# A change to a kernel

A Trainium2 kernel in Tile. Each change is traced through the code before it is run; then its result is given, and at the end why.

## The inputs

From the reference program:

~~~python
D_MODEL = 1024
BATCH = 1
SEQ = 2048
DEPTH = 1
PLE_DIM = 256
ROPE_THETA = 10000.0
RMS_EPS = 1e-6
Q_BLOCK = 128
D_MIX = D_MODEL
DIFF_WIDTH = D_MIX // 2
DIFF_HEADS = 4
DIFF_HD = DIFF_WIDTH // (2 * DIFF_HEADS)
MLA_WIDTH = D_MIX - DIFF_WIDTH
MLA_HEADS = 8
MLA_NOPE = 64
MLA_ROPE = 32
MLA_V = MLA_WIDTH // MLA_HEADS
MLA_Q_LORA = 384
MLA_KV_LORA = 128
SPLIT_SIZES = (DIFF_WIDTH, DIFF_WIDTH, DIFF_WIDTH, DIFF_WIDTH,
               MLA_Q_LORA, MLA_KV_LORA, MLA_ROPE, MLA_WIDTH)
D_IN = sum(SPLIT_SIZES)
kernel_name = "hymba_diffattn_mla_parallel_heads"
_drawn_inputs = setup_inputs
def setup_inputs(seed: int = 0) -> dict:
    key = jax.random.key(seed)
    ks = jax.random.split(key, 16)
    nrm = jax.random.normal
    f32 = jnp.float32
    x = nrm(ks[0], (BATCH, SEQ, D_MODEL), f32)
    p = nrm(ks[1], (DEPTH, BATCH, SEQ, PLE_DIM), f32)
    offset = jax.random.randint(ks[2], (BATCH, 1), 0, 1024, dtype=jnp.int32)
    positions = (offset + jnp.arange(SEQ, dtype=jnp.int32)[None, :]).astype(jnp.int32)
    norm_g = 1.0 + 0.02 * nrm(ks[3], (DEPTH, D_MODEL), f32)
    w_in = nrm(ks[4], (DEPTH, D_MODEL, D_IN), f32) * D_MODEL ** -0.5
    diff_lambda = 0.1 * nrm(ks[5], (DEPTH, 4, DIFF_HD), f32)
    diff_subln_g = 1.0 + 0.02 * nrm(ks[6], (DEPTH, 2 * DIFF_HD), f32)
    mla_q_norm_g = 1.0 + 0.02 * nrm(ks[7], (DEPTH, MLA_Q_LORA), f32)
    w_uq = nrm(ks[8], (DEPTH, MLA_Q_LORA, MLA_HEADS * (MLA_NOPE + MLA_ROPE)), f32) * MLA_Q_LORA ** -0.5
    mla_kv_norm_g = 1.0 + 0.02 * nrm(ks[9], (DEPTH, MLA_KV_LORA), f32)
    w_ukv = nrm(ks[10], (DEPTH, MLA_KV_LORA, MLA_HEADS * (MLA_NOPE + MLA_V)), f32) * MLA_KV_LORA ** -0.5
    w_out = nrm(ks[11], (DEPTH, D_MIX, D_MODEL), f32) * D_MIX ** -0.5
    w_ple = nrm(ks[12], (DEPTH, PLE_DIM, D_MODEL), f32) * PLE_DIM ** -0.5
    w_ple_gate = nrm(ks[13], (DEPTH, D_MODEL, D_MODEL), f32) * D_MODEL ** -0.5
    final_norm_g = 1.0 + 0.02 * nrm(ks[14], (D_MODEL,), f32)
    return {"x": x, "p": p, "positions": positions, "norm_g": norm_g, "w_in": w_in,
            "diff_lambda": diff_lambda, "diff_subln_g": diff_subln_g,
            "mla_q_norm_g": mla_q_norm_g, "w_uq": w_uq, "mla_kv_norm_g": mla_kv_norm_g,
            "w_ukv": w_ukv, "w_out": w_out, "w_ple": w_ple, "w_ple_gate": w_ple_gate,
            "final_norm_g": final_norm_g}
def setup_inputs(seed=0):
    import zlib
    import numpy as np
    out = dict(_drawn_inputs(seed))
    spreads = {}
    factors = {'norm_g': 4.945,
     'diff_lambda': 3.1,
     'diff_subln_g': 8.0,
     'mla_q_norm_g': 8.0,
     'mla_kv_norm_g': 8.0,
     'final_norm_g': 2.873}
    for name, (base, spread) in spreads.items():
        noise = np.random.default_rng([zlib.crc32(name.encode()), seed]).standard_normal(out[name].shape)
        drawn = base * np.exp(spread * noise) if base else spread * noise
        out[name] = __import__('jax').numpy.asarray(drawn.astype(out[name].dtype))
    for name, factor in factors.items():
        out[name] = (out[name] * factor).astype(out[name].dtype)
    return out
~~~

## The kernel

This version passes the check below. Parts that the changes do not touch are left out, as marked.

~~~python
from contextlib import ExitStack
from functools import partial
import concourse.bass as bass
import concourse.tile as tile
from concourse import mybir
from concourse._compat import with_exitstack
F32 = mybir.dt.float32
F32R = mybir.dt.float32r
BF16 = mybir.dt.bfloat16
I32 = mybir.dt.int32
AF = mybir.ActivationFunctionType
ALU = mybir.AluOpType
AX = mybir.AxisListType
PSUM = bass.MemoryType.PSUM
DRAM = bass.MemoryType.DRAM
P = 128
S = 2048
D = 1024
KT = D // P
NB = S // P
NT = S // 512
# ... lines 22 to 34 left out
WN = 6
# ... lines 36 to 38 left out
LAG = 3
GAP = 2
DROP = 3
TAIL = 2
def merge(a, b):
    ta, tb = sum(c for c, _ in a) or 1, sum(c for c, _ in b) or 1
    i = j = 0
    fa = fb = 0.0
    while i < len(a) or j < len(b):
        if j >= len(b) or (i < len(a) and fa + a[i][0] / ta <= fb + b[j][0] / tb):
            fa += a[i][0] / ta
            a[i][1]()
            i += 1
        else:
            fb += b[j][0] / tb
            b[j][1]()
            j += 1
@with_exitstack
def tile_hymba(ctx, tc, a, out):
    nc = tc.nc
    V, A, G, T = nc.vector, nc.scalar, nc.gpsimd, nc.tensor
    dram = ctx.enter_context(tc.tile_pool(name="dram", bufs=1, space=DRAM))
# ... lines 61 to 64 left out
    gate_s = [scratch(f"gate_s{b}", [P, D]) for b in range(NB)]
    tab_s = [scratch(f"tab_s{t}", [2, P, 512]) for t in range(NT)]
    rr_s = scratch("rr_s", [NB, P])
# ... lines 68 to 70 left out
    v_s = [scratch(f"v_s{t}", [4, P, D]) for t in range(NT)]
    qr_s = [scratch(f"qr_s{t}", [2, 2, P, 512]) for t in range(NT)]
    zd_s = [scratch(f"zd_s{g}", [256, 512]) for g in range(NB // 2)]
    zm_s = [scratch(f"zm_s{t}", [512, 512]) for t in range(NT)]
    const = ctx.enter_context(tc.tile_pool(name="const", bufs=1))
    ident = const.tile([P, P], F32, name="ident")
    norm_g = const.tile([P, KT], F32, name="norm_g")
# ... lines 78 to 84 left out
    half = const.tile([P, NB], F32, name="half")
# ... lines 86 to 88 left out
    r_all = const.tile([P, NB], F32, name="r_all")
# ... lines 90 to 92 left out
        V.tensor_scalar(dst, ss, scalar1=1.0 / n, scalar2=EPS, op0=ALU.mult, op1=ALU.add)
        G.tensor_tensor(dst, dst, half[:, :w], op=ALU.pow)
    def split_ps(hi, lo, ps):
        A.copy(hi, ps)
        V.tensor_sub(lo, ps, hi.bitcast(F32))
    xpool = ctx.enter_context(tc.tile_pool(name="xpool", bufs=6))
    KV = {}
    def load_pair(pr):
        def keys(t):
            if t == 0:
                KV[pr] = [xpool.tile([P, 2, NT, 512], F32R, name="kall", tag="big") for _ in range(2)]
# ... lines 104 to 108 left out
        def vals(t):
            if t == 0:
                v = xpool.tile([P, NT, 4, 2, 130], F32R, name="vall", tag="vbig", bufs=2)
                KV[pr].append(v)
# ... lines 113 to 125 left out
    def load_q(pr, t, tiles=None):
        for e in range(2):
            if tiles is None:
                qh, ql = (home["sb"].tile([P, 512], F32R, name=f"Q{x}", tag=f"Q{x}{e}", bufs=QB) for x in "HL")
# ... lines 130 to 136 left out
    def prep(pr, t):
        box = {}
        def rmax(e, j, c):
            if (e, j, c) == (e, 0, 0):
                box[e] = home["sb"].tile([P, 4, 4], F32, name="mx", tag="mx", bufs=2)
            q = QH[pr, t, e][0:96, j * P:(j + 1) * P]
            w = 512 if c < t else (j + 1) * P
            pm = home["ps"].tile([P, 512], F32, name="pm", tag=home["tag"])
# ... lines 145 to 151 left out
        def row(e):
            m4 = box[e][:, :, 0]
            if t > 0:
                m4 = home["sb"].tile([P, 4], F32, name="m4", tag="m4", bufs=2)
                V.reduce_max(m4, box[e][:, :, :t + 1], axis=AX.X)
            pm = home["ps"].tile([P, 512], F32, name="pm4", tag=home["tag"])
            T.transpose(pm[:4, :P], m4, ident)
            mr = home["row"]([4, P], F32R, name="mr")
            A.mul(mr, pm[:4, :P], -1.0)
# ... lines 161 to 165 left out
    with ExitStack() as c1:
        first = c1.enter_context(ExitStack())
        raw = first.enter_context(tc.tile_pool(name="p1raw", bufs=3))
        tab = first.enter_context(tc.tile_pool(name="p1t", bufs=1))
        sm = first.enter_context(tc.tile_pool(name="p1s", bufs=1))
        trig = c1.enter_context(tc.tile_pool(name="p1c", bufs=1, side="right"))
        cosn = trig.tile([P, NB, 16], F32, name="cosn")
        sinn = trig.tile([P, NB, 16], F32, name="sinn")
        wpool = c1.enter_context(tc.tile_pool(name="p1w", bufs=10, side="right"))
        ev = c1.enter_context(tc.tile_pool(name="p1ev", bufs=7, side="right"))
        ps = c1.enter_context(tc.tile_pool(name="p1ps", bufs=5, space=PSUM))
        pst = c1.enter_context(tc.tile_pool(name="p1pst", bufs=3, space=PSUM))
# ... lines 178 to 180 left out
        def load_x(t, k):
            if k == 0:
                tg = dict(tag="big") if t < 3 else dict(tag="vbig", bufs=2)
                xh[t] = xpool.tile([P, KT, 512], F32R, name=f"xh{t}", **tg)
                xl[t] = xpool.tile([P, KT, 512], F32R, name=f"xl{t}", **tg)
            xr = (raw if t > 0 else ev).tile([P, 512], F32, name="xr", tag="raw" if t > 0 else "e")
            nc.sync.dma_start(out=xr, in_=a["xT"][k * P:(k + 1) * P, t * 512:(t + 1) * 512])
            A.mul(xh[t][:, k], xr, norm_g[:, k:k + 1])
            if k == 0:
                sq[t] = tab.tile([P, 512], F32, name="sq", tag="sq")
                A.activation(sq[t], xr, AF.Square)
            else:
                s1 = ev.tile([P, 512], F32, name="s1", tag="e")
                A.activation(s1, xr, AF.Square)
                G.tensor_add(sq[t], sq[t], s1)
            V.scalar_tensor_tensor(xl[t][:, k], xr, norm_g[:, k:k + 1], xh[t][:, k].bitcast(F32),
                                   op0=ALU.mult, op1=ALU.subtract)
        def load_w(c0, w, also=None):
            hs, ls_ = [], []
            for k in range(KT):
# ... lines 201 to 204 left out
                h = wpool.tile([P, 512], F32R, name="wh", tag="wh")
                l = wpool.tile([P, 512], F32R, name="wl", tag="wl")
                V.tensor_copy(h[:, :w], wr[:, :w])
                V.tensor_sub(l[:, :w], wr[:, :w], h[:, :w].bitcast(F32))
                hs.append(h)
                ls_.append(l)
            return hs, ls_
        def mm_s(b, wh, wl, w):
            t, o = b // 4, (b % 4) * P
            pt = ps.tile([P, 512], F32, name="ps")
            for k in range(KT):
                h, l = xh[t][:, k, o:o + P], xl[t][:, k, o:o + P]
                T.matmul(pt[:, :w], lhsT=h, rhs=wh[k][:, :w], start=(k == 0), stop=False)
                T.matmul(pt[:, :w], lhsT=h, rhs=wl[k][:, :w], start=False, stop=False)
                T.matmul(pt[:, :w], lhsT=l, rhs=wh[k][:, :w], start=False, stop=(k == KT - 1))
            return pt
        def norms(t):
            pn = pst.tile([P, 512], F32, name="pn", tag="tp")
# ... lines 223 to 225 left out
            rsqrt_mean(rt, pn[:, 0:4], D, 4)
        inv = sm.tile([P, 2], F32, name="inv", bufs=1)
        inv16 = sm.tile([P, 16], F32, name="inv16", bufs=1)
        pin = sm.tile([P, NB], I32, name="pin", bufs=1)
        pf = sm.tile([P, NB], F32, name="pf", bufs=1)
        def sincos(ang, cos, sin, shape):
# ... lines 232 to 239 left out
            A.activation(n, r, AF.Abs)
            A.activation(sin, r, AF.Sin)
            A.activation(cos, n, AF.Sin, scale=-1.0, bias=hpi)
        def tables():
# ... lines 244 to 248 left out
            nc.sync.dma_start(out=ld, in_=a["diff_lambda"].partition_broadcast(P))
# ... lines 250 to 253 left out
            A.activation(ls, ls, AF.Exp)
            V.tensor_sub(neglam, ls[:, 1:2], ls[:, 0:1])
            V.tensor_scalar_add(neglam, neglam, -LAM_INIT)
            rtp = pst.tile([P, 512], F32, name="rtp", tag="tp")
            T.transpose(rtp[:NB, :P], r_all, ident)
            rT = ev.tile([NB, P], F32, name="rT", tag="e")
            V.tensor_copy(rT, rtp[:NB, :P])
            nc.sync.dma_start(out=rr_s, in_=rT)
            nc.sync.dma_start(out=inv, in_=a["c_inv"])
            for c in range(S // 256):
                sl = slice(c * 256, (c + 1) * 256)
                pi = tab.tile([P, 256], I32, name="pi", tag="te", bufs=7)
                nc.sync.dma_start(out=pi, in_=a["pos_row"][sl].partition_broadcast(P))
                rb = tab.tile([P, 256], F32, name="rb", tag="te", bufs=7)
                nc.sync.dma_start(out=rb, in_=rr_s[2 * c:2 * c + 2, :].rearrange("b p -> (b p)").partition_broadcast(P))
# ... lines 269 to 276 left out
                o = slice(c % 2 * 256, c % 2 * 256 + 256)
# ... lines 278 to 281 left out
            nc.sync.dma_start(out=inv16, in_=a["c_inv16"].partition_broadcast(P))
            angn = tab.tile([P, NB, 16], F32, name="angn", tag="te", bufs=7)
            for b in range(NB):
                V.tensor_scalar_mul(angn[:, b], inv16, pf[:, b:b + 1])
            sincos(angn, cosn, sinn, [P, NB, 16])
        warm = sm.tile([P, 1], F32, name="warm", bufs=1)
        A.activation(warm, ones, AF.Silu)
        wg = load_w(1536, 512, also=0)
        nc.sync.dma_start(out=ident, in_=a["c_ident"])
        nc.sync.dma_start(out=qg, in_=a["qg"])
        nc.sync.dma_start(out=kg, in_=a["kg"])
        V.tensor_copy(ident_b, ident)
        def gate_evac(b, pt, c0, w, g0):
            gt = ev.tile([P, 512], F32, name="gt", tag="e")
            A.activation(gt[:, :w], pt[:, c0:c0 + w], AF.Silu, scale=r_all[:, b:b + 1])
            nc.sync.dma_start(out=gate_s[b][:, g0:g0 + w], in_=gt[:, :w])
        for b in range(NB):
            if b == 3 * NB // 4:
                wn = load_w(1024, 512)
            pt = mm_s(b, *wg, 512)
# ... lines 302 to 308 left out
        wg, wn = wn, load_w(0, 512)
        tables()
        for b in range(NB):
            pt = mm_s(b, *wg, 512)
            vt = ev.tile([P, 512], F32, name="vt", tag="e")
            A.mul(vt, pt, r_all[:, b:b + 1])
            nc.sync.dma_start(out=dv_s[b // 4][(b % 4) * P:(b % 4 + 1) * P, :], in_=vt)
        for m in range(2):
            wg, wn = wn, (load_w(512, 512) if m == 0 else load_w(2560, 272))
            for t in range(NT):
# ... lines 319 to 322 left out
                for g in range(4):
                    pt = ps.tile([P, 512], F32, name="ps")
                    for k in range(KT):
                        h, l = wg[0][k][:, g * P:(g + 1) * P], wg[1][k][:, g * P:(g + 1) * P]
                        T.matmul(pt, lhsT=h, rhs=xh[t][:, k], start=(k == 0), stop=False)
                        T.matmul(pt, lhsT=h, rhs=xl[t][:, k], start=False, stop=False)
                        T.matmul(pt, lhsT=l, rhs=xh[t][:, k], start=False, stop=(k == KT - 1))
# ... lines 330 to 338 left out
                    A.copy(th, t1)
# ... lines 340 to 342 left out
        wg, wn = wn, load_w(2832, 272)
        krn = [tab.tile([P, 8, 32], F32, name="krn", tag="te", bufs=7) for _ in range(2)]
        for b in range(NB):
            pt = mm_s(b, *wg, 272)
            gate_evac(b, pt, 32, 240, 512)
            kx = tab.tile([P, 32], F32, name="kx", tag="kx", bufs=2)
            A.mul(kx, pt[:, 0:32], r_all[:, b:b + 1])
# ... lines 350 to 356 left out
        wg, wn = wn, load_w(2048, 512)
        def k_turn(t):
            tp = pst.tile([P, 512], F32, name="tpk", tag="tp")
            for j in range(4):
                T.transpose(tp[:32, j * P:(j + 1) * P], krn[t // 2][:, t % 2 * 4 + j], ident)
# ... lines 362 to 364 left out
            split_ps(kh[0:32], kl, tp[:32])
            nc.sync.dma_start(out=kr_s[t][0], in_=kh.bitcast(F32))
            nc.sync.dma_start(out=kr_s[t][1, 0:32], in_=kl.bitcast(F32))
        for b in range(NB):
            pt = mm_s(b, *wg, 272)
# ... lines 370 to 372 left out
        urt = [[wpool.tile([P, 2, 256], F32R, name="ur", tag=tg) for _ in range(2)] for tg in ("wh", "wl")]
        urh, url = ([x[k // 2][:, k % 2] for k in range(3)] for x in urt)
        for k in range(3):
            wr = raw.tile([P, 512], F32, name="wr2", tag="raw")
            nc.sync.dma_start(out=wr[:, :256], in_=a["w_uq"][k * P:(k + 1) * P, 512:768])
            A.mul(urh[k], wr[:, :256], qg[:, k:k + 1])
# ... lines 379 to 381 left out
        upw = c1.enter_context(tc.tile_pool(name="p1u", bufs=1))
# ... lines 383 to 385 left out
        def load_up(src, g, hi, lo):
            wst = ev.tile([P, 512], F32, name="wst", tag="e")
            nc.sync.dma_start(out=wst, in_=src)
            A.mul(hi, wst, g)
# ... lines 390 to 396 left out
        def latent(b):
            pt = mm_s(b, *wn, 512)
            cx = cxs[b] = ev.tile([P, 512], F32, name="cx", tag="e")
            A.mul(cx, pt, r_all[:, b:b + 1])
            s2 = ev.tile([P, 2], F32, name="s2", tag="s2", bufs=4)
            A.activation(pt[:, :384], cx[:, :384], AF.Square, accum_out=s2[:, 0:1])
            A.activation(pt[:, 384:], cx[:, 384:], AF.Square, accum_out=s2[:, 1:2])
# ... lines 404 to 408 left out
        def turn(b):
            t, cx = b // 4, cxs[b]
            if b % 4 == 0:
                cT[t] = xpool.tile([P, 2, 4, 512], F32R, name=f"cT{t}", tag="big")
            tp = pst.tile([P, 4, P], F32, name="tpc", tag="tp")
            for j in range(4):
                T.transpose(tp[:, j], cx[:, j * P:(j + 1) * P], ident)
            o = (b % 4) * P
            split_ps(cT[t][:, 0, :, o:o + P], cT[t][:, 1, :, o:o + P], tp)
        def q_rotary(b):
            t, j = b // 4, b % 4
            pt = ps.tile([P, 512], F32, name="ps")
# ... lines 421 to 438 left out
        def q_turn(b):
            t, j, qn = b // 4, b % 4, qns.pop(b)
            tp = pst.tile([P, 2, P], F32, name="tpq", tag="tp")
            for hf in range(2):
                T.transpose(tp[:, hf], qn[:, hf * P:(hf + 1) * P], ident)
            qh = ev.tile([P, 2, P], F32R, name="qrh", tag="e")
            ql = ev.tile([P, 2, P], F32R, name="qrl", tag="e")
            split_ps(qh, ql, tp)
# ... lines 447 to 450 left out
        home.update(sb=upw, ps=pst, tag="tp", row=partial(ev.tile, tag="e"))
        maxes = []
        def stage():
            if not box:
                box.append(xpool.tile([P, 4, 2, 512], F32R, name="stage", tag="big"))
            box.append(None)
            return box[0][:, len(box) % 4]
        def up(t):
            c = cT[t]
            def keys(pr):
                pk = ps.tile([P, 512], F32, name="ps")
                wh, wl = (x[:, pr * P:(pr + 1) * P] for x in uk[0])
                T.matmul(pk, lhsT=wh, rhs=c[:, 0, 3], start=True, stop=False)
                T.matmul(pk, lhsT=wh, rhs=c[:, 1, 3], start=False, stop=False)
                T.matmul(pk, lhsT=wl, rhs=c[:, 0, 3], start=False, stop=True)
                put(pk, k_s[pr][t])
            def queries(pr):
                pq = ps.tile([P, 512], F32, name="ps")
                for k in range(3):
                    wh, wl = (x[:, k, pr * P:(pr + 1) * P] for x in (uqh, uql))
                    T.matmul(pq, lhsT=wh, rhs=c[:, 0, k], start=(k == 0), stop=False)
                    T.matmul(pq, lhsT=wh, rhs=c[:, 1, k], start=False, stop=False)
                    T.matmul(pq, lhsT=wl, rhs=c[:, 0, k], start=False, stop=(k == 2))
                put(pq, q_s[pr][t])
            def put(src, to):
                x = stage()
                split_ps(x[:, 0], x[:, 1], src)
                nc.sync.dma_start(out=to.rearrange("i p s -> p i s"), in_=x.bitcast(F32))
            def values(j):
                pv = ps.tile([P, 512], F32, name="ps")
# ... lines 481 to 486 left out
                split_ps(x[:, :, 1], x[:, :, 0], pvv)
                nc.sync.dma_start(out=v_s[t][j], in_=x.rearrange("p h i d -> p (h i d)").bitcast(F32))
            return [lambda pr=pr, f=f: f(pr) for pr in range(4) for f in (keys, queries, values)]
        turned, fresh, ups = 0, [], []
        for b in range(NB + 3):
            n = min(b, NB, max(0, 2 * (b - 3)))
            if b < NB:
# ... lines 494 to 498 left out
            fresh = list(range(turned, n))
# ... lines 500 to 504 left out
            if b in (12, 16):
                pair0[0].pop(0)()
            if b == NB:
                q0 = xpool.tile([P, 2, 2, 2, 512], F32R, name="q0", tag="vbig", bufs=2)
# ... lines 509 to 511 left out
                pair0[1].pop(0)()
                pair0[1].pop(0)()
            ups = ups[n_up:] + [f for t in range(turned // 4, n // 4) for f in up(t)]
            turned = n
        for i, f in enumerate(ups):
# ... lines 517 to 520 left out
            if len(ups) - 1 - i == 12:
                pair0[0].pop(0)()
                pair0[1].pop(0)()
            if len(ups) - 1 - i == 9:
                pair0[0].pop(0)()
        for g in maxes:
            g()
        pair0[1].pop(0)()
    heads = {}
    def load_head(h):
        ts = list(range(NT)) if h % 2 == 0 else list(reversed(range(NT)))
        hd = heads[h] = {}
        def begin():
            for t in ts:
                tg = dict(tag="vbig", bufs=2) if h % 2 == 1 and t >= 2 else dict(tag="big")
                hd[t] = xpool.tile([P, 7, 512], F32R, name="hd", **tg)
# ... lines 537 to 546 left out
    with ExitStack() as c2:
        wp = c2.enter_context(tc.tile_pool(name="p2k", bufs=1, reuse_waits="tile"))
        sb = c2.enter_context(tc.tile_pool(name="p2s", bufs=2, reuse_waits="tile"))
        ps_m = c2.enter_context(tc.tile_pool(name="p2psm", bufs=3, space=PSUM, reuse_waits="tile"))
        ps_s = c2.enter_context(tc.tile_pool(name="p2pss", bufs=3, space=PSUM, reuse_waits="tile"))
        ps_o = c2.enter_context(tc.tile_pool(name="p2pso", bufs=1, space=PSUM, reuse_waits="tile"))
        home.update(sb=sb, ps=ps_m, tag="m", row=partial(sb.tile, tag="mr", bufs=4))
        s3 = c2.enter_context(tc.tile_pool(name="p2s3", bufs=6, reuse_waits="tile"))
        waiting = []
        def defer(n, f, who):
            waiting.append([n, f, who])
        def tick():
            for x in waiting:
                x[0] -= 1
            while waiting and min(x[0] for x in waiting) <= 0:
                i = next(i for i, x in enumerate(waiting) if x[0] <= 0)
                waiting.pop(i)[1]()
# ... lines 564 to 568 left out
        class Run:
# ... lines 570 to 577 left out
            def scores(self, kc):
                pr, t, e = self.pr, self.t, self.e
                qh, ql = QH[pr, t, e], QL[pr, t, e]
                pt = ps_s.tile([P, 512], F32, name="pst")
                ph = s3.tile([P, 512], F32R, name="ph", tag="ph", bufs=LAG + GAP + 2)
# ... lines 583 to 589 left out
                A.activation(ph[:, o:], pt[:, o:], AF.Exp, scale=SC_M)
                A.activation(pt[:, o:], pt[:, o:], AF.Exp, scale=SC_M)
                self.p[kc] = ph, None
                defer(SUB, lambda: self.error(kc, pt, ph, o), None)
                if kc == 0:
                    self.acc = sb.tile([P, 512], F32, name="acc", tag="acc")
                    if t == 0:
                        V.tensor_copy(self.acc, ph.bitcast(F32))
                elif kc == 1 and t > 0:
                    G.tensor_add(self.acc, self.p[0][0].bitcast(F32), ph.bitcast(F32))
                elif not self.by_pe(kc):
                    eng = V if (pr, t) == (3, 3) and kc % TAIL == TAIL - 1 else G
                    eng.tensor_add(self.acc[:, o:], ph[:, o:].bitcast(F32), self.acc[:, o:])
            def error(self, kc, pt, ph, o):
                pl = s3.tile([P, 512], F32R, name="pl", tag="pl")
                self.p[kc] = ph, pl
                V.tensor_sub(pl[:, o:], pt[:, o:], ph[:, o:].bitcast(F32))
            def av(self, kc):
# ... lines 608 to 610 left out
                ph, pl = self.p.pop(kc)
                c, j, o = self.where(kc)
                vv = KV[self.pr][2][:, c, j, self.e]
                T.matmul(self.po[:, o:], lhsT=vv[:, 0:128], rhs=ph[:, o:], start=(kc == 0), stop=(kc == self.n - 1))
                T.matmul(self.po2[:65, o:], lhsT=vv[:, 64:129], rhs=pl[:, o:], start=(kc == 0), stop=False)
                if self.by_pe(kc):
                    T.matmul(self.po2[:65, o:], lhsT=selh, rhs=ph[:, o:], start=False, stop=False)
            def gather(self):
                T.matmul(self.po2[:65], lhsT=sel, rhs=self.acc, start=False, stop=True)
                ot = self.ot = sb.tile([P, 512], F32, name="ot", tag="ot", bufs=1)
                u = sb.tile([64, 512], F32, name="u", tag="u", bufs=1)
                A.copy(ot[:65], self.po2[:65])
                A.copy(u, self.po[64:128])
                defer(1, lambda: V.tensor_add(ot[0:64], self.po[0:64], ot[0:64]), self)
                defer(2, lambda: G.tensor_add(ot[0:64], ot[0:64], u), self)
            def store(self):
# ... lines 627 to 629 left out
                for j in range(4):
                    T.transpose(pz[:, j, 0:65], self.ot[0:65, j * P:(j + 1) * P], ident[0:65, 0:65])
                rs = sb.tile([P, 4, 1], F32, name="rs", tag="rs")
                V.reciprocal(rs, pz[:, :, 64:65])
                zt = sb.tile([P, 4, 64], F32, name="zt", tag="zt", bufs=1)
# ... lines 635 to 637 left out
        def stream(runs):
# ... lines 639 to 641 left out
            for i, (r, kc) in enumerate(seq):
# ... lines 643 to 645 left out
                when.setdefault(at, []).append(i)
            main, start, late, i = [], [], {}, 0
            while i < len(seq) or any(x >= i for x in when) or any(x >= i for x in late):
                if i < len(seq):
                    r, kc = seq[i]
                    w = 1 - r.where(kc)[2] / 512
                    if kc == 0:
                        start.append(len(main))
                    main.append((0.7 * w, 0.6 * w, lambda r=r, kc=kc: r.scores(kc)))
                for x in when.get(i, ()):
                    r, kc = seq[x]
                    w = 1 - r.where(kc)[2] / 512
                    main.append((0.47 * w, 0, lambda r=r, kc=kc: r.av(kc)))
                    if kc == r.n - 1:
                        main.append((0.9, 0.7, r.gather))
                        late[i + DROP] = r
                if i in late:
                    main.append((0.4, 0.6, late[i].store))
# ... lines 664 to 666 left out
        steps = [(pr, t) for pr in range(4) for t in range(NT)]
        main, start = stream([Run(pr, t, e) for pr, t in steps for e in range(2)])
        side, loads = [], []
        for i, (pr, t) in enumerate(steps):
            early = start[max(0, 2 * (i - QB + 1))]
            if i > 1:
                loads.append((early, lambda pr=pr, t=t: load_q(pr, t)))
            if t == 0 and pr > 0:
                ks, vs = load_pair(pr)
                loads += [(start[8 * pr - 5 + n], f) for n, f in enumerate(ks)]
                loads += [(start[8 * pr - 4 + n] + 4, f) for n, f in enumerate(vs)]
            for e, x in enumerate(prep(pr, t) if i > 1 else ()):
                side += [(2 * i + e, max(0, 2 * (i - QB + 1) + 1), y) for y in x]
        place = [0] * len(side)
        n, slack = len(side) - 1, 0.0
        for p in reversed(range(len(main))):
            pe, dve, _ = main[p]
            slack = min(slack + RHO * pe - dve, SLACK)
            while n >= 0 and slack > 0 and start[side[n][0]] - MARGIN >= p:
                pe, dve, _ = side[n][2]
                slack += RHO * pe - dve
                place[n] = max(p, start[max(0, side[n][1])])
                n -= 1
        for n in range(1, len(side)):
            place[n] = max(place[n], place[n - 1])
        tail = load_head(0)
        a0 = start[2 * len(steps) - 2]
        todo = [(p, -1, f) for p, f in loads] + [(p, 0, x[2][2]) for p, x in zip(place, side)] + [(p, 2, x[2]) for p, x in enumerate(main)]
        todo += [(a0 + (len(main) - a0) * j // len(tail), 3, x[1]) for j, x in enumerate(tail)]
        for _, kind, f in sorted(todo, key=lambda x: x[:2]):
            f()
            if kind == 2:
                tick()
        while waiting:
            tick()
    def mix(b, zg, gt):
        t, o = b // 4, (b % 4) * P
        nc.sync.dma_start(out=zg[:, 0:512], in_=zd_s[b // 2][b % 2 * P:(b % 2 + 1) * P, :])
        nc.sync.dma_start(out=zg[:, 512:1024], in_=zm_s[t][o:o + P, :])
        nc.sync.dma_start(out=gt, in_=gate_s[b])
# ... lines 707 to 712 stand in the diff
        s3 = c3.enter_context(tc.tile_pool(name="p3s3", bufs=3, reuse_waits="tile"))
        pp = c3.enter_context(tc.tile_pool(name="p3p", bufs=1, reuse_waits="tile"))
        ps_s = c3.enter_context(tc.tile_pool(name="p3pss", bufs=3, space=PSUM, reuse_waits="tile"))
        ps_t = c3.enter_context(tc.tile_pool(name="p3pst", bufs=1, space=PSUM, reuse_waits="tile"))
        ps_o = c3.enter_context(tc.tile_pool(name="p3pso", bufs=1, space=PSUM, reuse_waits="tile"))
        nc.sync.dma_start(out=sg, in_=a["subln_g"].partition_broadcast(P))
        V.tensor_scalar_mul(sg, sg, 1.0 - LAM_INIT)
        wt = {}
        def load_out():
            tasks = []
            def piece(n):
                k, c = n // 4, n % 4
                if n % 8 == 0:
                    wt[k // 2] = xpool.tile([P, 2, 2, D], F32R, name="wo", tag="big")
                w = wt[k // 2]
                sl = slice(c * 256, (c + 1) * 256)
                ws = sb.tile([P, 256], F32, name="ws", tag="ws", bufs=3)
                nc.sync.dma_start(out=ws, in_=a["w_out"][k * P:(k + 1) * P, sl])
# ... lines 731 to 736 stand in the diff
            t, j = b // 4, b % 4
            n = (b + 1) * P
            nu = (n + 1023) // 1024
            st = {}
            def unit(m, u):
                hd = heads[h]
# ... lines 743 to 749 stand in the diff
                w = min(1024, n - u * 1024)
                for c in range((w + 511) // 512):
                    cw = min(512, w - c * 512)
                    kc = 2 * u + c
                    last = kc == t
                    o = pu[:, c * 512:c * 512 + cw]
                    q = hd[t][:, 3 * m, j * P:(j + 1) * P]
                    T.matmul(o, lhsT=q, rhs=hd[kc][:, 3 * m + 1, :cw], start=True, stop=False)
                    T.matmul(o, lhsT=q, rhs=hd[kc][:, 3 * m + 2, :cw], start=False, stop=not last)
                    if last:
                        T.matmul(o[:, cw - P:cw], lhsT=ident_b, rhs=mask_b, start=False, stop=True)
                V.reduce_max(st["x", m][:, u:u + 1], pu[:, :w], axis=AX.X)
            def expo(m):
                mx, ssum = st["x", m], st["s"]
                nm = sm.tile([P, 1], F32, name="nm", tag="nm", bufs=4)
                if nu == 2:
                    V.tensor_scalar(nm, mx[:, 0:1], scalar1=mx[:, 1:2], scalar2=-SC_D, op0=ALU.max, op1=ALU.mult)
                else:
                    V.tensor_scalar_mul(nm, mx[:, 0:1], -SC_D)
                for u in range(nu):
                    w = min(1024, n - u * 1024)
                    A.activation(st[m][:, u * 1024:u * 1024 + w], st["u", m, u][:, :w], AF.Exp, scale=SC_D, bias=nm,
                                 accum_out=ssum[:, m, u:u + 1])
                if nu == 2:
                    V.tensor_add(ssum[:, m, 0:1], ssum[:, m, 0:1], ssum[:, m, 1:2])
            def combine():
                ssum = st["s"]
                rc = sm.tile([P, 2], F32, name="rc", tag="rc", bufs=8)
                V.reciprocal(rc, ssum[:, :, 0])
                cc = sm.tile([P, 1], F32, name="cc", tag="cc", bufs=4)
                V.scalar_tensor_tensor(cc, ssum[:, 0, 0:1], rc[:, 1:2], neglam, op0=ALU.mult, op1=ALU.mult)
                for c in range(nu):
                    sl = slice(c * 1024, min(n, (c + 1) * 1024))
                    V.scalar_tensor_tensor(st[0][:, sl], st[1][:, sl], cc, st[0][:, sl], op0=ALU.mult, op1=ALU.add)
                probs[h, b] = st[0], rc[:, 0:1]
            for m in range(2):
                for u in range(nu):
                    w = min(1024, n - u * 1024)
                    tasks.append((w / 512 * 0.45, lambda m=m, u=u: unit(m, u)))
                tasks.append((0.3, lambda m=m: expo(m)))
            tasks.append((0, combine))
            return tasks
        def weigh(h, g):
            tasks = []
            st = {}
            nk = 2 * g + 2
            def turn(u):
                if u == 0:
                    st["po"] = ps_o.tile([P, 256], F32, name="pod")
                    st["p"] = [probs[h, 2 * g + j] for j in range(2)]
                tp = ps_t.tile([P, 2, 256], F32, name="tpa", tag="tpa")
                ah = s3.tile([P, 2, 256], F32, name="ah", tag="ah")
                st[u] = ah
                for i in range(2):
                    kc = 2 * u + i
                    for j in range(2):
                        if kc <= 2 * g + j:
                            T.transpose(tp[:, i, j * P:(j + 1) * P], st["p"][j][0][:, kc * P:(kc + 1) * P], ident)
                if u < g:
                    A.copy(ah, tp)
                else:
                    A.copy(ah[:, 0], tp[:, 0])
                    A.copy(ah[:, 1, P:], tp[:, 1, P:])
            def mul(u):
                for i in range(2):
                    kc = 2 * u + i
                    vv = heads[h][kc // 4][:, 6, (kc % 4) * P:(kc % 4 + 1) * P].bitcast(F32)
                    o = P if kc == nk - 1 else 0
                    T.matmul(st["po"][:, o:], lhsT=vv, rhs=st[u][:, i, o:], start=(kc == 0),
                             stop=(kc == nk - 1))
            def finish():
                ot = sb.tile([P, 256], F32, name="otd", tag="otd", bufs=1)
                A.copy(ot, st["po"])
                pz = ps_t.tile([P, 2, 256], F32, name="pzd", tag="tpa")[:, 0]
                s4 = sb.tile([P, 2], F32, name="s4", tag="s4")
                junk = sb.tile([P, P], F32, name="junkd", tag="junkd", bufs=1)
                for j in range(2):
                    T.transpose(pz[:, j * P:(j + 1) * P], ot[:, j * P:(j + 1) * P], ident)
                zo = sb.tile([P, 256], F32, name="zo", tag="otd", bufs=1)
                A.copy(zo, pz)
                for j in range(2):
                    A.activation(junk, zo[:, j * P:(j + 1) * P], AF.Square, scale=st["p"][j][1], accum_out=s4[:, j:j + 1])
                rsqrt_mean(s4, s4, P, 2)
                zt = sb.tile([P, 2, P], F32, name="ztd", tag="ztd", bufs=1)
                for j in range(2):
                    V.tensor_mul(s4[:, j:j + 1], s4[:, j:j + 1], st["p"][j][1])
                    V.scalar_tensor_tensor(zt[:, j], zo[:, j * P:(j + 1) * P], s4[:, j:j + 1], sg, op0=ALU.mult,
                                           op1=ALU.mult)
                nc.sync.dma_start(out=zd_s[g][:, h * P:(h + 1) * P].rearrange("(j p) d -> p j d", p=P), in_=zt)
            for u in range(g + 2):
                if u <= g:
                    tasks.append((0.45, lambda u=u: turn(u)))
                if u > 0:
                    tasks.append((0.86, lambda u=u: mul(u - 1)))
            tasks.append((0.1, finish))
            return tasks
        order = [(h, g if h % 2 == 0 else NB // 2 - 1 - g) for h in range(4) for g in range(NB // 2)]
        blocks = [(h, 2 * g + j) for h, g in order for j in range(2)]
        LEAD = 3
        for x in blocks[:LEAD]:
            merge(block(*x), [])
        pending, wload = [], load_out()
        for i, (h, g) in enumerate(order):
            if i % 8 == 0 and h < 3:
                pending = load_head(h + 1)
            if h == 3:
                pending, wload = pending + wload[:WN], wload[WN:]
# ... lines 857 to 868 stand in the diff
        sb = c4.enter_context(tc.tile_pool(name="p4s", bufs=2, reuse_waits="tile"))
        rp = c4.enter_context(tc.tile_pool(name="p4r", bufs=1, reuse_waits="tile"))
        wp = c4.enter_context(tc.tile_pool(name="p4w", bufs=1, reuse_waits="tile"))
# ... lines 872 to 890 stand in the diff
                    A.copy(hi[k][:, sl], wr[:, sl])
                    V.tensor_sub(lo[k][:, sl], wr[:, sl], hi[k][:, sl].bitcast(F32))
        fg = wp.tile([P, D], F32, name="fg")
        def transpose_split(src, nm, bufs, to=None):
            hi, lo = to or [rp.tile([P, KT, P], F32R, name=nm + x, tag=nm + x, bufs=bufs) for x in "hl"]
            for g in range(2):
                tp = pst.tile([P, 4, P], F32, name="tp4", tag="tp4")
                for j in range(4):
                    k = g * 4 + j
                    T.transpose(tp[:, j], src[:, k * P:(k + 1) * P], ident)
                split_ps(hi[:, g * 4:g * 4 + 4], lo[:, g * 4:g * 4 + 4], tp)
            return hi, lo
        def product(pt, xh_, xl_, wh, wl, kts, nc_=2):
            for c in range(nc_):
                sl = slice(c * D // nc_, (c + 1) * D // nc_)
                for k in range(kts):
# ... lines 907 to 946 stand in the diff
            product(p2, hh, hl, *wg, KT, parts)
            sg4 = rg.tile([P, D], F32, name="sg4", tag="sg4")
            s4 = sb.tile([P, 4], F32, name="s44", tag="s44")
            for c in range(parts):
                sl = slice(c * D // parts, (c + 1) * D // parts)
                A.activation(sg4[:, sl], p2[:, sl], AF.Sigmoid)
                V.tensor_mul(sg4[:, sl], p3[:, sl], sg4[:, sl])
                V.tensor_add(xr[:, sl], xr[:, sl], sg4[:, sl])
                A.activation(sg4[:, sl], xr[:, sl], AF.Square, accum_out=s4[:, c:c + 1])
            if parts == 4:
                V.tensor_add(s4[:, 0:2], s4[:, 0:2], s4[:, 2:4])
            V.tensor_add(s4[:, 0:1], s4[:, 0:1], s4[:, 1:2])
            rsqrt_mean(s4[:, 0:1], s4[:, 0:1], D, 1)
            for c in range(parts // 2):
                sl = slice(c * 2 * D // parts, (c + 1) * 2 * D // parts)
                V.scalar_tensor_tensor(sg4[:, sl], xr[:, sl], s4[:, 0:1], fg[:, sl], op0=ALU.mult, op1=ALU.mult)
                nc.sync.dma_start(out=out[b * P:(b + 1) * P, sl], in_=sg4[:, sl])
def kernel(x, p, positions, norm_g, w_in, diff_lambda, diff_subln_g, mla_q_norm_g, w_uq,
           mla_kv_norm_g, w_ukv, w_out, w_ple, w_ple_gate, final_norm_g):
    import numpy as np
    import concourse.bacc as bacc
    from concourse.bass_utils import run_bass_kernel_spmd
    x2 = np.asarray(x)[0]
    inv64 = (10000.0 ** (-np.arange(0, 64, 2) / 64)).astype(np.float32)
    inv32 = (10000.0 ** (-np.arange(0, 32, 2) / 32)).astype(np.float32)
    rows = np.arange(P)
    uq = np.asarray(w_uq)[0].reshape(384, 8, 96)
    ukv = np.asarray(w_ukv)[0].reshape(128, 8, 128)
    pos = np.asarray(positions)[0]
    arrays = {
        "x": x2,
        "xT": x2.T,
        "pT": np.asarray(p)[0, 0].T,
        "pos_row": pos,
        "pos_col": pos.reshape(NB, P).T,
        "norm_g": np.asarray(norm_g)[0].reshape(KT, P).T,
        "w_in": np.asarray(w_in)[0],
        "diff_lambda": np.asarray(diff_lambda)[0],
        "subln_g": np.asarray(diff_subln_g)[0],
        "qg": np.asarray(mla_q_norm_g)[0].reshape(3, P).T,
# ... lines 987 to 990 left out
        "w_ple": np.asarray(w_ple)[0],
        "w_gate": np.asarray(w_ple_gate)[0],
        "final_g": np.asarray(final_norm_g),
        "c_ident": np.eye(P, dtype=np.float32),
        "c_mask": np.where(rows[None, :] > rows[:, None], np.float32(-1e30), np.float32(0)).astype(np.float32),
        "c_inv": np.stack([inv64[rows % 32], np.where((rows // 32) % 2 == 0, 1, -1)], axis=1).astype(np.float32),
# ... lines 997 to 1002 left out
    o = nc.dram_tensor("out", (S, D), F32, kind="ExternalOutput").ap()
# ... lines 1004 to 1006 left out
    return r.results[0]["out"].reshape(1, S, D)
~~~

## The check

Each version is built for the chip and then run in the instruction-level simulator with its race detector on. The run must end, and the outputs must be finite and agree with the reference within bounds. A version can fail by a data race, a semaphore race, a deadlock, NaN or inf, wrong values, a read of memory that it has not written, or a refusal by the build. The simulator fills memory that was never written with NaN and refuses most reads of bytes that still belong to an earlier tile. Tile gives a tile its slot at its first write; tiles of one tag take their slots in the order in which the code first writes them, while other ready work may be reordered; a deadlock over slots is found when the kernel is built. The race detector takes semaphore waits and drains, with what follows from them, as order. Queue order serves between TensorE's matmuls and transposes, except in the row-tile case below; on another engine it does not order a compute instruction's write after an earlier compute instruction's read, whatever the distance. It also counts as data races, when nothing orders them, two engines on one PSUM bank and 32-partition quadrant, reads included; two matmuls from different row tiles of one tiling mode into one bank and quadrant; and two Pool instructions in which different Q7 cores both read or both write the same 16 partitions, the cores being counted from each operand's start partition. A wait on an engine's compute instruction covers its earlier compute instructions. Most reads of SBUF or PSUM bytes last written under another tensor's name are refused, padding included.

## Change 1, to the kernel above

~~~diff
--- before.py
+++ after.py
@@ -707,6 +707,7 @@
         for g in range(2):
             G.tensor_mul(zg[:, g * 512:(g + 1) * 512], zg[:, g * 512:(g + 1) * 512], gt[:, g * 512:(g + 1) * 512])
     SC_D = 64.0 ** -0.5
+    top = ctx.enter_context(tc.tile_pool(name="p3t", bufs=1)).tile([P, D], F32, name="top")
     with ExitStack() as c3:
         sm = c3.enter_context(tc.tile_pool(name="p3m", bufs=4, reuse_waits="tile"))
         sb = c3.enter_context(tc.tile_pool(name="p3s", bufs=2, reuse_waits="tile"))
@@ -731,6 +732,42 @@
                 A.copy(w[:, k % 2, 0, sl], ws)
                 V.tensor_sub(w[:, k % 2, 1, sl], ws, w[:, k % 2, 0, sl].bitcast(F32))
             return [(0.3, lambda n=n: piece(n)) for n in range(4 * KT)]
+        gates = {}
+        def load_gate(k2):
+            w = gates[k2] = xpool.tile([P, 2, 2, D], F32R, name="wg", tag="big")
+            def piece(n):
+                k, sl = n // 4, slice(n % 4 * 256, (n % 4 + 1) * 256)
+                ws = sb.tile([P, 256], F32, name="ws", tag="ws", bufs=3)
+                nc.sync.dma_start(out=ws, in_=a["w_gate"][(2 * k2 + k) * P:(2 * k2 + k + 1) * P, sl])
+                A.copy(w[:, k, 0, sl], ws)
+                V.tensor_sub(w[:, k, 1, sl], ws, w[:, k, 0, sl].bitcast(F32))
+            return [(0.3, lambda n=n: piece(n)) for n in range(8)]
+        side = {}
+        def lay(b, x):
+            zg = side["zg", b] = pp.tile([P, 2, D], F32, name="zgd", tag="pb0", bufs=5)
+            mix(b, zg[:, 0], zg[:, 1])
+            if b == NB - 1:
+                nc.sync.dma_start(out=top, in_=a["x"][b * P:(b + 1) * P, :])
+        def turn_z(b, g, to):
+            tp = ps_t.tile([P, 4, P], F32, name="tpz", tag="tpa")
+            for j in range(4):
+                k = 4 * g + j
+                T.transpose(tp[:, j], side["zg", b][:, 0, k * P:(k + 1) * P], ident)
+            split_ps(to[:, 0, 4 * g:4 * g + 4], to[:, 1, 4 * g:4 * g + 4], tp)
+        def top_part(c, k0, n):
+            if k0 == 0:
+                side["p", c] = ps_s.tile([P, 1024], F32, name="pu")
+            o, z = side["p", c][:, 0:512], side["z"]
+            sl = slice(c * 512, (c + 1) * 512)
+            for k in range(k0, k0 + n):
+                wh, wl = (wt[k // 2][:, k % 2, i, sl] for i in range(2))
+                T.matmul(o, lhsT=z[:, 0, k], rhs=wh, start=(k == 0), stop=False)
+                T.matmul(o, lhsT=z[:, 0, k], rhs=wl, start=False, stop=False)
+                T.matmul(o, lhsT=z[:, 1, k], rhs=wh, start=False, stop=(k == KT - 1))
+            if k0 + n == KT:
+                V.tensor_add(top[:, sl], o, top[:, sl])
+        def make_z():
+            side["z"] = pp.tile([P, 2, KT, P], F32R, name="zdt", tag="pb0", bufs=5)
         probs = {}
         def block(h, b):
             tasks = []
@@ -743,7 +780,7 @@
                 if m == 0 and u == 0:
                     st["s"] = sm.tile([P, 2, 2], F32, name="ssum", tag="ssum", bufs=4)
                 if u == 0:
-                    st[m] = pp.tile([P, S], F32, name="pb", tag=f"pb{m}", bufs=(6 if m == 0 else 2))
+                    st[m] = pp.tile([P, S], F32, name="pb", tag=f"pb{m}", bufs=(5 if m == 0 else 2))
                     st["x", m] = sm.tile([P, 2], F32, name="mxd", tag="mxd", bufs=4)
                 pu = ps_s.tile([P, 1024], F32, name="pu")
                 st["u", m, u] = pu
@@ -857,12 +894,27 @@
             n = -(-len(pending) // max(1, HE - i % 8)) if h < 3 else len(pending)
             ld, pending = pending[:n], pending[n:]
             nxt = [x for y in blocks[LEAD + 2 * i:LEAD + 2 * i + 2] for x in block(*y)]
+            more = []
+            if i == len(order) - 5:
+                lay(NB - 1, top)
+            if i == len(order) - 4:
+                make_z()
+                more = [(0.45, lambda g=g: turn_z(NB - 1, g, side["z"])) for g in range(2)]
+            if i == len(order) - 3:
+                pending = pending + load_gate(0)
+                lay(NB - 2, None)
+                more = [(1.4, lambda k=k: top_part(0, k, 2)) for k in range(0, KT, 2)]
             if i == len(order) - 2:
-                mixed = xpool.tile([P, 2, D], F32, name="mixed", tag="vbig", bufs=2)
-                mix(NB - 1, mixed[:, 0], mixed[:, 1])
+                turned = xpool.tile([P, 2, KT, P], F32R, name="turned", tag="vbig", bufs=2)
+                more = [(1.4, lambda k=k: top_part(1, k, 2)) for k in range(0, KT, 2)]
+                more += [(0.45, lambda g=g: turn_z(NB - 2, g, turned)) for g in range(2)]
             both = []
             merge([(c, lambda x=(c, f): both.append(x)) for c, f in weigh(h, g)],
                   [(c, lambda x=(c, f): both.append(x)) for c, f in ld])
+            if more:
+                work, both = both, []
+                merge([(c, lambda x=(c, f): both.append(x)) for c, f in work],
+                      [(c, lambda x=(c, f): both.append(x)) for c, f in more])
             merge(both, nxt)
     with ExitStack() as c4:
         rg = c4.enter_context(tc.tile_pool(name="p4g", bufs=2, reuse_waits="tile"))
@@ -872,19 +924,19 @@
         ps = c4.enter_context(tc.tile_pool(name="p4ps", bufs=3, space=PSUM, reuse_waits="tile"))
         pst = c4.enter_context(tc.tile_pool(name="p4pst", bufs=2, space=PSUM, reuse_waits="tile"))
         wo = [[wt[k // 2][:, k % 2, i] for k in range(KT)] for i in range(2)]
-        turned = xpool.tile([P, 2, KT, P], F32R, name="turned", tag="vbig", bufs=2)
         wg, wl = [[], []], [[], []]
-        for k in range(KT):
-            if k % 2 == 0:
-                tg = dict(tag="vbig", bufs=2) if k >= 4 else dict(tag="big")
-                w = xpool.tile([P, 2, 2, D], F32R, name="wg", **tg)
-            for i in range(2):
-                wg[i].append(w[:, k % 2, i])
+        for k2 in range(KT // 2):
+            if k2 > 0:
+                tg = dict(tag="vbig", bufs=2) if k2 >= 2 else dict(tag="big")
+                gates[k2] = xpool.tile([P, 2, 2, D], F32R, name="wg", **tg)
+            for k in range(2):
+                for i in range(2):
+                    wg[i].append(gates[k2][:, k, i])
         for i in range(2):
             for k in range(2):
                 wl[i].append(wp.tile([P, D], F32R, name=f"wl{i}{k}"))
         def load_split(hi, lo, src, kts):
-            for k in range(kts):
+            for k in kts:
                 wr = rg.tile([P, D], F32, name="wr4", tag="sg4")
                 for sl in (slice(0, 512), slice(512, 1024)):
                     nc.sync.dma_start(out=wr[:, sl], in_=src[k * P:(k + 1) * P, sl])
@@ -907,40 +959,51 @@
                     T.matmul(pt[:, sl], lhsT=xh_[:, k], rhs=wh[k][:, sl], start=(k == 0), stop=False)
                     T.matmul(pt[:, sl], lhsT=xh_[:, k], rhs=wl[k][:, sl], start=False, stop=False)
                     T.matmul(pt[:, sl], lhsT=xl_[:, k], rhs=wh[k][:, sl], start=False, stop=(k == kts - 1))
-        st = {}
-        def load_mix(b):
-            if b == NB - 1:
-                zg = mixed[:, 0]
-            else:
-                zg = sb.tile([P, D], F32, name="zg", tag="zg")
-                mix(b, zg, sb.tile([P, D], F32, name="gt4", tag="gt4", bufs=1))
-            xr = sb.tile([P, D], F32, name="xr4", tag="xr4")
-            nc.sync.dma_start(out=xr, in_=a["x"][b * P:(b + 1) * P, :])
+        rows, zs, emb = {NB - 1: top}, {}, {}
+        def load_rows(b):
+            rows[b] = sb.tile([P, D], F32, name="xr4", tag="xr4", bufs=2) if (NB - 1 - b) % 3 else top
+            nc.sync.dma_start(out=rows[b], in_=a["x"][b * P:(b + 1) * P, :])
+        def load_z(b):
+            zg = sb.tile([P, D], F32, name="zg", tag="zg", bufs=2)
+            mix(b, zg, rg.tile([P, D], F32, name="gt4", tag="sg4"))
+            return zg
+        def load_emb(b):
             pr = sb.tile([P, 2, P], F32, name="pr4", tag="pr4", bufs=1)
             nc.sync.dma_start(out=pr, in_=a["pT"][:, b * P:(b + 1) * P].rearrange("(k p) s -> p k s", p=P))
-            ph = rp.tile([P, 2, P], F32R, name="ph4", tag="ph4")
-            pl = rp.tile([P, 2, P], F32R, name="pl4", tag="pl4")
+            ph = rp.tile([P, 2, P], F32R, name="ph4", tag="ph4", bufs=1)
+            pl = rp.tile([P, 2, P], F32R, name="pl4", tag="pl4", bufs=1)
             V.tensor_copy(ph, pr)
             V.tensor_sub(pl, pr, ph.bitcast(F32))
-            st[b] = zg, xr, ph, pl
-        zh, zl = transpose_split(mixed[:, 0], "zt4", 2, (turned[:, 0], turned[:, 1]))
-        load_mix(NB - 1)
-        load_split(*wl, a["w_ple"], 2)
-        load_split(*wg, a["w_gate"], KT)
-        nc.sync.dma_start(out=fg, in_=a["final_g"].partition_broadcast(P))
-        for b in reversed(range(NB)):
-            zg, xr, ph, pl = st.pop(b)
-            if b > 0:
-                load_mix(b - 1)
+            emb[b] = ph, pl
+        def add_z(b, z):
             p1 = ps.tile([P, D], F32, name="p1", tag="p4")
-            product(p1, zh, zl, *wo, KT)
+            product(p1, *z, *wo, KT)
             for c in range(2):
                 sl = slice(c * 512, (c + 1) * 512)
-                V.tensor_add(xr[:, sl], p1[:, sl], xr[:, sl])
+                V.tensor_add(rows[b][:, sl], p1[:, sl], rows[b][:, sl])
+        load_rows(NB - 2)
+        load_emb(NB - 1)
+        load_split(*wl, a["w_ple"], range(2))
+        zg = load_z(NB - 3)
+        load_split(*wg, a["w_gate"], range(2, 6))
+        nc.sync.dma_start(out=fg, in_=a["final_g"].partition_broadcast(P))
+        add_z(NB - 2, (turned[:, 0], turned[:, 1]))
+        load_split(*wg, a["w_gate"], range(6, KT))
+        for b in reversed(range(NB)):
+            xr = rows.pop(b)
+            if b > 1:
+                z = transpose_split(zg, "zt4", 2)
+                load_rows(b - 2)
+            if b > 2:
+                zg = load_z(b - 3)
+            if b < NB - 1 and b > 0:
+                add_z(b - 1, zn)
+            if b > 1:
+                zn = z
+            p3 = ps.tile([P, D], F32, name="p3", tag="p4")
+            product(p3, *emb.pop(b), *wl, 2)
             if b > 0:
-                zh, zl = transpose_split(st[b - 1][0], "zt4", 2)
-            p3 = ps.tile([P, D], F32, name="p3", tag="p4")
-            product(p3, ph, pl, *wl, 2)
+                load_emb(b - 1)
             hh, hl = transpose_split(xr, "ht4", 1)
             p2 = ps.tile([P, D], F32, name="p2", tag="p4")
             parts = 2 if b > 0 else 4
~~~

### Trace

1. Hunks, in order.
- `top`: new [P, D] tile (4096 bytes per partition) in a `ctx` pool outside c3.
- `load_gate`: `xpool` tag "big", `ws` slots. `lay` puts `zgd` in tag "pb0". `turn_z` uses `ps_t` tag "tpa" (bufs=1). `top_part` uses the `pu` slots. `make_z` puts `zdt` in "pb0".
- `block`: tag "pb0" goes from 6 slots to 5.
- Loop: tasks at i = 27, 28, 29, 30 (`len(order)` is 32). `mixed` goes and `turned` moves up to i = 30.
- Phase 4: `gates[1..3]`; `load_split` takes a range; `gt4` moves to tag "sg4"; rows, z and emb are handled separately.

2. Space. In phase 3 "pb0" gives back 8192 bytes and `top` takes 4096, a net fall. In phase 4 `gt4` leaves `sb` (4096 bytes) and `top` adds 4096, so the sum is level. Space closes.

3. "big" slots. Six exist: `wo` holds four in h = 3 and head 3 holds two (t = 1, 0). The append of `load_gate(0)` follows `ld, pending = ...` at i = 29, so its pieces are issued at i = 30. `hd[1]` is last read in `weigh(3, 2)` at i = 29, earlier in the code. Eight pieces cover k = 0, 1, four column quarters, hi and lo. `gates[1]` takes the slot of `hd[0]`. This closes.

4. "vbig". `turned` (i = 30) takes the slot of `hd[3]`, last read for g = 6 at i = 25; `gates[2]` takes that of `hd[2]`, last read for g = 4 at i = 27. `gates[3]` is first written by `load_split(..., range(6, KT))`, after `add_z(NB - 2, ...)` has read `turned`. No cycle here.

5. "pb0" in steady state. Before iteration i, blocks 0 to 2i+2 are issued. `weigh` i reads 2i and 2i+1; 2i+3 and 2i+4 are added. That makes at most five live, so five slots suffice with nothing else in the tag. Question: do `zgd` and `zdt` still fit?

6. i = 27. `lay(NB - 1, top)` comes first. First-write order in the tag is 54, 55, 56, zg15, 57, 58. The first five fill the slots. Block 58 takes the slot of 54 and the next tile takes that of 55, both freed by the transposes of `weigh` 27. Those need only "tpa", `s3` and `po`, none waiting on 58. No cycle at i = 27.

7. i = 28, `weigh(3, 3)`. Costs are turn 0.45, mul 0.86, finish 0.1: t0, t1, m0, t2, m1, t3, m2, m3, finish, total 5.34. `ld` has six `wload` pieces (WN = 6, 24 to 29), total 1.8. Fractions for weigh: 0.084, 0.169, 0.330, 0.414, 0.575, 0.659; pieces step by 0.167. `merge` gives t0, ld, t1, m0, ld, t2, ld, m1, t3, ...; cumulative cost is 0.45, 0.75, 1.2, 2.06, 2.36, 2.81, 3.11, 3.97, 4.42 of 7.14.

8. Merge with `more` (two of 0.45, fractions 0.5 and 1.0). The third piece stands at 0.436, at most 0.5, and goes first. m1 would reach 0.556, above 0.5, so `turn_z(15, 0)` is issued before m1 and therefore before t3. `turn_z(15, 1)` falls near the end.

9. Merge with `nxt`. Block 59 is b = 5 (n = 768): unit 0.675, expo 0.3, twice. Block 60 is b = 2 (n = 384): 0.3375, 0.3, twice. The total is 3.225. The unit of 59 stands at 0.209 and its first `expo` at 0.302. On the other list (total 8.04) m0 is 0.256, the second piece 0.294, t2 0.350, the third piece 0.387 and turn_z0 0.443. So `expo(0)` of 59 is issued before t2, thus before turn_z0. First-write order is 58, 59, zdt, 60.

10. Which "pb0" tiles are live at the first write of `zdt`?
- 56 and 57: b = 6 and 7. `turn(3)` covers kc = 6, 7 and transposes both under `if kc <= 2 * g + j`. Neither is released before t3.
- 58: read by `weigh` 29.
- 59: just written, and also read by `weigh` 29.
- zg15: read by turn_z0 and turn_z1.
That is five tiles in five slots. `zdt` must wait for 56 or 57, hence for t3; zg15 cannot come free first, since turn_z1 also reads it and needs the "tpa" slot after turn_z0.

11. Can t3 run before that write? `turn_z` does `tp = ps_t.tile(..., tag="tpa")`, four transposes, then `split_ps(to[:, 0, ...], to[:, 1, ...], tp)`, whose `A.copy` is the first write of `zdt`. `turn(3)` also writes a "tpa" tile, and the pool has one slot. Within the tag first writes keep code order, so t3's tile comes after turn_z0's. The turn_z0 tile is released only after both instructions of `split_ps` have read it. Other ready work may move, but t3 is not ready.

12. The cycle: `A.copy` into `zdt` waits for a "pb0" slot; that needs the transposes of t3 out of 56 or 57; those need "tpa"; "tpa" is held by turn_z0 until the same `A.copy`. Would a nearby cost alter the order? The margin is 0.556 against 0.5 for m1, and 0.302 against 0.443 for `expo` before turn_z0, so neither is a rounding matter. With a sixth slot `zdt` would have had room.

13. Remaining places. `turn_z` and `turn` write the same PSUM shape size (2048 bytes). `top_part` fills one bank of `pu`, with start at k = 0 and stop at k = 7; its groups are in separate tiles. In phase 4, `rows` for b = 12, 9, ... reuse `top` after `rows.pop` of b+3 has been finished in code. `zn` is set at b = 15 before its use at b = 14. At b = 1 the z for row 0 is the one formed at b = 2. None shows a second fault.

14. The slot cycle at i = 28 follows from printed costs and slot counts, does not depend on timing, and is met while the kernel is built. The forecast is a deadlock over slots between "pb0" and "tpa".

Verdict before the run: it deadlocks (chance of passing: 6 in 100).

### Result

The version deadlocked.

~~~text
DeadlockException: Deadlock detected!
Tile wg_16680 (needed by I-16823, InstTensorCopy from kernel.py::742) is waiting for a slot of tag 'big' of pool 'xpool' (bufs=6); all of that tag's slots are held by hd_14614, hd_14615, wo_15825, wo_16076, wo_16320, wo_16537.
Tile ws_16863 (needed by I-16864, InstDMACopy from kernel.py::741) is waiting for a slot of tag 'ws' (without tag= or offset=, a tile's tag is its name) of pool 'p3s' (bufs=3); all of that tag's slots are held by ws_16821, ws_16833, ws_16859.
Tile tpa_16605 (needed by I-16607, InstMatmult from kernel.py::844) is waiting for a slot of tag 'tpa' (without tag= or offset=, a tile's tag is its name) of pool 'p3pst' (bufs=1); all of that tag's slots are held by tpz_16579.
Tile zdt_16528 (needed by I-16584, InstTensorCopy from kernel.py::96) is waiting for a slot of tag 'pb0' of pool 'p3p' (bufs=5); all of that tag's slots are held by pb_16304, pb_16399, pb_16468, pb_16550, zgd_16372.
If the tiles on a line above must be live at the same time, raise bufs= for their tag or give some of them another tag.
  line 1067, in kernel: with tile.TileContext(nc) as tc:
~~~

## Trying a fix

Steps 10 to 12 found it: `zdt_16528` is the missing "pb0" slot, `tpa_16605` is the tile of `turn(3)`, and `tpz_16579` holds its slot. The `wg` and `ws` lines stand behind them. The repair must issue both `turn_z` calls after `turn(3)`.

~~~diff
--- before.py
+++ after.py
@@ -898,7 +898,4 @@
             if i == len(order) - 5:
                 lay(NB - 1, top)
-            if i == len(order) - 4:
-                make_z()
-                more = [(0.45, lambda g=g: turn_z(NB - 1, g, side["z"])) for g in range(2)]
             if i == len(order) - 3:
                 pending = pending + load_gate(0)
@@ -917,4 +914,8 @@
                       [(c, lambda x=(c, f): both.append(x)) for c, f in more])
             merge(both, nxt)
+            if i == len(order) - 4:
+                make_z()
+                for g in range(2):
+                    turn_z(NB - 1, g, side["z"])
     with ExitStack() as c4:
         rg = c4.enter_context(tc.tile_pool(name="p4g", bufs=2, reuse_waits="tile"))
~~~

First writes in "pb0" now run 58, 59, 60, `zdt`. `turn(3)` frees 56 and 57, one slot for 60 and one for `zdt`; the tile of `lay(NB - 2, None)` then takes that of `zgd`. Block 61 waits only for `turn(2)` of `weigh(3, 2)`, which needs neither "pb0" nor `pu`. Slot counts and space totals stay. The risk is a phase 4 fault that the deadlock hid, or a space total resting on left-out lines. Chance of passing: 84 in 100.

The patched version passed the check.

The check accepts the patched version, so with both `turn_z` calls placed after `merge(both, nxt)` the build finds no slot cycle and the later phases raise no fault in the simulator; it was not run on a chip. It cures the fault for the check. It gives up the interleaving of these two turns with `weigh(3, 3)` and with blocks 59 and 60 in code order. Placing the turns after `turn(3)` is one repair, not the only one, so "must" above is too strong: a slot for `zdt` beyond the five, in "pb0" or under another tag, would also break this cycle if SBUF has room. `turn_z` for row 14 stays merged, since it writes "vbig".

## Why change 1 failed

The rule that decides is Tile's: a tile takes its slot at its first write, and tiles of one tag are first written in code order. A tile that holds the single "tpa" slot must therefore not wait for a "pb0" slot that only a later "tpa" tile can free.

Before the change "pb0" had six slots and carried blocks only, of which five are live at most; `mixed` and `turned` stood in "vbig", and no side transpose shared "tpa" with `weigh`.

On a chip. The build stops while the instructions are being ordered, so no program exists and nothing reaches a chip.

The trace in hindsight. The forecast was right. Steps 10 and 11 decided it, resting on the merge order of steps 7 to 9, and these hold. The first result left the later checks of steps 4 and 13 open, since the build stopped. The patched version keeps `load_gate(0)`, `top_part` and the phase 4 row logic, and shows no fault there in the simulator. Step 12's sixth slot was not run.

To carry over. When side work is merged into a stream that shares a slot tag and a one-slot PSUM tag with it, replay the merge and list the live tiles at the side tile's first write. If they fill the tag's slots, check that at least one of them can be released without the PSUM slot the side work already holds.
